# A change to a kernel

A Trainium2 kernel in raw Bass. Each change is traced through the code before it is run; then its result is given, and at the end why.

## The inputs

From the reference program:

~~~python
D_MODEL = 1024
BATCH = 1
SEQ = 1024
DEPTH = 2
N_HEADS_A = 8
HEAD_DIM = 64
WIDTH_A = N_HEADS_A * HEAD_DIM
N_IDX_HEADS = 8
IDX_DIM = 32
TOPK_MAX = 256
Q_BLOCK = 128
IDX_SCALE = (N_IDX_HEADS ** -0.5) * (IDX_DIM ** -0.5)
N_GROUPS_B = 8
GROUP_DIM_B = 64
WIDTH_B = N_GROUPS_B * GROUP_DIM_B
CHUNK = 128
IN_SPLITS = (WIDTH_A, HEAD_DIM, HEAD_DIM, N_IDX_HEADS * IDX_DIM, IDX_DIM, N_IDX_HEADS, WIDTH_B, WIDTH_B)
IN_WIDTH = WIDTH_A + 2 * HEAD_DIM + N_IDX_HEADS * IDX_DIM + IDX_DIM + N_IDX_HEADS + 2 * WIDTH_B
CONV_WIDTH = 31
D_FF = 4 * D_MODEL
ROPE_THETA = 10000.0
EPS = 1e-6
N_EVEN = (DEPTH + 1) // 2
N_ODD = DEPTH // 2
kernel_name = "hybrid_dsa_gmlp_conformer_block"
_drawn_inputs = setup_inputs
def setup_inputs(seed: int = 0) -> dict:
    key = jax.random.key(seed)
    ks = jax.random.split(key, 24)
    f32 = jnp.float32
    nrm = lambda k, shape, scale: jax.random.normal(k, shape, f32) * scale
    gain = lambda k, shape: 1.0 + 0.05 * jax.random.normal(k, shape, f32)
    x = jax.random.normal(ks[0], (BATCH, SEQ, D_MODEL), f32)
    offs = jax.random.randint(ks[1], (BATCH, 1), 0, 1024, dtype=jnp.int32)
    positions = (offs + jnp.arange(SEQ, dtype=jnp.int32)[None, :]).astype(jnp.int32)
    return {
        "x": x,
        "positions": positions,
        "ev_g_norm": gain(ks[2], (N_EVEN, D_MODEL)),
        "ev_w_in": nrm(ks[3], (N_EVEN, D_MODEL, IN_WIDTH), D_MODEL ** -0.5),
        "ev_g_q": gain(ks[4], (N_EVEN, HEAD_DIM)),
        "ev_g_k": gain(ks[5], (N_EVEN, HEAD_DIM)),
        "ev_g_kidx": gain(ks[6], (N_EVEN, IDX_DIM)),
        "ev_g_vb": gain(ks[7], (N_EVEN, WIDTH_B)),
        "ev_w_s": nrm(ks[8], (N_EVEN, N_GROUPS_B, CHUNK, CHUNK), 0.5 * CHUNK ** -0.5),
        "ev_b_s": 1.0 + nrm(ks[9], (N_EVEN, N_GROUPS_B, CHUNK), 0.05),
        "ev_w_out": nrm(ks[10], (N_EVEN, WIDTH_A + WIDTH_B, D_MODEL), (WIDTH_A + WIDTH_B) ** -0.5),
        "od_g_norm": gain(ks[11], (N_ODD, D_MODEL)),
        "od_w_pw1": nrm(ks[12], (N_ODD, D_MODEL, 2 * D_MODEL), D_MODEL ** -0.5),
        "od_w_dw": nrm(ks[13], (N_ODD, CONV_WIDTH, D_MODEL), CONV_WIDTH ** -0.5),
        "od_b_dw": nrm(ks[14], (N_ODD, D_MODEL), 0.01),
        "od_g_conv": gain(ks[15], (N_ODD, D_MODEL)),
        "od_w_pw2": nrm(ks[16], (N_ODD, D_MODEL, D_MODEL), D_MODEL ** -0.5),
        "ff_g_norm": gain(ks[17], (DEPTH, D_MODEL)),
        "ff_w1": nrm(ks[18], (DEPTH, D_MODEL, D_FF), D_MODEL ** -0.5),
        "ff_w2": nrm(ks[19], (DEPTH, D_FF, D_MODEL), 0.5 * D_FF ** -0.5),
    }
def setup_inputs(seed=0):
    import zlib
    import numpy as np
    out = dict(_drawn_inputs(seed))
    spreads = {}
    factors = {'ev_g_q': 8.0,
     'ev_g_k': 8.0,
     'ev_g_kidx': 5.064,
     'ev_g_vb': 7.143,
     'od_b_dw': 6.855,
     'ev_b_s': 4.107,
     'od_g_norm': 3.249,
     'od_g_conv': 3.043}
    for name, (base, spread) in spreads.items():
        noise = np.random.default_rng([zlib.crc32(name.encode()), seed]).standard_normal(out[name].shape)
        drawn = base * np.exp(spread * noise) if base else spread * noise
        out[name] = __import__('jax').numpy.asarray(drawn.astype(out[name].dtype))
    for name, factor in factors.items():
        out[name] = (out[name] * factor).astype(out[name].dtype)
    return out
~~~

## The kernel

This version passes the check below. Parts that the changes do not touch are left out, as marked.

~~~python
from contextlib import ExitStack
import numpy as np
import concourse.bass as bass
from concourse import mybir
ALU = mybir.AluOpType
ACT = mybir.ActivationFunctionType
F32 = mybir.dt.float32
F32R = mybir.dt.float32r
I32 = mybir.dt.int32
BF16 = mybir.dt.bfloat16
AX_X = mybir.AxisListType.X
P = 128
# ... lines 13 to 15 left out
HALF = 512
# ... lines 17 to 40 left out
STAGES = [("wout", 0, WOUT, 8), ("ff0", 0, FF0, 64), ("wout", 1, WOUT, 8), ("pw1", 0, PW1, 16),
          ("ff0", 1, FF0, 64), ("pw1", 1, PW1, 16),
# ... lines 43 to 47 left out
    _n += _count
NUNIT = _n
AHEAD = 3
NORM_AT, Q_AT = (3, 2), 6
CAT_AT = ((2, 5), (1, 4))
LAST_CAT_AT = 7
def cats_at(half, a):
    t, h = a // 8, a % 8
    found = [(t - 1, g) for g in range(2) if h == CAT_AT[half][g] and t % 4]
    if h == LAST_CAT_AT and t % 4 == 3:
        found.append((t, 0))
    return found
IN_FLIGHT = (4, 2)
KEYS_TURN = {(5, 3): 0, (6, 1): 1, (6, 7): 2, (7, 6): 3, (19, 1): 4, (20, 1): 5, (21, 1): 6, (22, 1): 7}
QI_TURN = {(7, 2): 2, (8, 6): 3, (20, 7): 4, (24, 0): 5}
LOGIT_PLAN = {8: 4, 9: 4, 10: 4, 11: 4, **{at: 3 for at in range(21, 31)}, 31: 2}
LATE = 6
QI_LATE = {25: 6, 27: 7}
TOPK_PLAN = {11: 1, 12: 1, 13: 1, 14: 1, 15: 1, 18: 1, 24: 1, 25: 1}
TOPK_BESIDE = (12, 13, 14, 15, 20, 21, 22, 23)
LEFT_OUT = P // 8
assert sum(TOPK_PLAN.values()) + len(TOPK_BESIDE) == LEFT_OUT
TOPK_ALONE = (26, 26, 27, 27, 28, 29, 30)
TOPK_BEHIND = [4 * LEFT_OUT + 2 * n for n in range(len(TOPK_ALONE), ROUNDS - LEFT_OUT)]
TOPK_HEADS = [n in (12, 14, 15, 16, 17, 18, 20, 21, 22) for n in range(64)]
assert sum(TOPK_HEADS) == len(TOPK_BEHIND)
STEPS_01 = 2 * (LEFT_OUT + ROUNDS)
KEY_TILES = (4, 5, 6, 7)
BY_SIGN = (6, 7)
KEY_BITS = 31
# ... lines 78 to 85 stand in the diff
X_SQUARES = {9: (0, 1), 10: (2, 3, 4), 11: (5, 6, 7)}
SPATIAL_AT = {(14, -1): 0, (15, -1): 1, (16, -1): 2, (19, -1): 3, (26, 0): 4, (27, 2): 5, (28, 2): 6, (29, -1): 7}
Q_FIRST = (29, -1)
SLOTS_AT = {(29, 2): 0, (29, 5): 1, (30, 0): 2, (30, 3): 3, (30, 6): 4, (31, 0): 5, (31, 3): 6, (31, 6): 7}
QI_ROTATE = {4: 2, 6: 3, 19: 4, 20: 5, 27: 6, 28: 7}
Q_ROTATE = {8: 0, 11: 1, 29: 2, 31: 3}
LOGIT_TILES = [(t, h, c0, min(c0 + HALF, P * (t + 1))) for t in range(2, 8) for h in range(IH)
               for c0 in range(0, P * (t + 1), HALF)]
def chunk_of(s):
    return ORDER[s // 16][s // 4 % 4]
def processed(s):
    return {3: 4, 4: 3}.get(s, s)
def step_of(c, t):
    return 16 * (t // 4) + 4 * ORDER[t // 4].index(c) + t % 4
def turned_at(half, a):
    if a in (32, 33, 34) and half:
        return 32 if a == 32 else None
    b = a - 2 if half else a - 1 if a <= HEADS else a - 3
    first = 32 * half if half or a <= HEADS else HEADS
    return b if first <= b < 32 * half + 32 else None
def summed_at(half, a):
    if a in (34, 35) and half:
        return 32 if a == 34 else None
    b = a - 3 if half else a - 2 if a <= HEADS + 1 else a - 4
    first = 32 * half if half or a <= HEADS + 1 else HEADS
    return b if first <= b < 32 * half + 32 else None
def slots_of(half):
    return range(32 * half, 32 * half + 36 - half)
def units_behind(s):
    return {0: (s + 4, s + 5), 1: (s + 5,), 2: (s + 5,), 3: ()}[s % 4] if 4 <= s < NSTEP - 4 else ()
# ... lines 116 to 126 left out
def transposition_groups():
    groups = []
    for s in range(NSTEP):
        for _, _, kind, t in events(s):
            if kind in ("k", "qi"):
                groups += [(kind, t, g) for g in range(1 + (kind == "qi"))]
    for half in range(2):
# ... lines 134 to 146 left out
    return {key: n for n, key in enumerate(groups)}
# ... lines 148 to 152 left out
UPS = {("ff0", 0): 0, ("ff0", 1): 32, ("ff1", 0): 64, ("ff1", 1): 64 + 8 * SOLO}
# ... lines 154 to 174 left out
def loads_of(m):
    return [n for n, load in enumerate(W_LOADS) if load[0] == m]
# ... lines 177 to 187 left out
CONV_IN = {("ff0", 1): "conv0", ("ff1", 0): "conv1"}
# ... lines 189 to 228 left out
def build(nc, x_t, positions, inv_freq, weights, gains, g_head, g_vb, w_s, b_s, w_dw, out_t):
    with ExitStack() as ctx:
        base = (nc.sbuf_base + 31) // 32 * 32
        def put(name, at, shape, dt=F32):
            size = int(np.prod(shape[1:])) * 4
            return nc.alloc_sbuf_tensor_at(name, shape, dt, offset=base + at), at + size
        KB = 1024
        h_buf, _ = put("h_buf", 0, [P, 2, KT, HALF], F32R)
        hid_buf, _ = put("hid_buf", 32 * KB, [P, 2, KT, HALF], F32R)
        first_p, _ = put("first_p", 32 * KB, [P, 2, KT, HALF])
        w_buf, _ = put("w_buf", 64 * KB, [P, 2, KT, HALF], F32R)
        raw, _ = put("raw", 96 * KB, [P, 2, KT, P])
        xt0, _ = put("xt0", 104 * KB, [P, KT, HALF])
        xt1, _ = put("xt1", 120 * KB, [P, KT, HALF])
# ... lines 243 to 249 left out
        pos_i, _ = put("pos_i", at_pos, [P, 8], I32)
# ... lines 251 to 253 left out
        for half in range(2):
# ... lines 255 to 261 left out
        q_tok, _ = put("q_tok", 120 * KB, [P, 8, HEADS, HD])
        x_in, _ = put("x_in", 120 * KB, [P, KT, HALF])
# ... lines 264 to 279 left out
        early, _ = put("early", a, [P, 2, KT, P])
        qi_t6, _ = put("qi_t6", a, [P, IH, P], F32R)
        qi_t7, _ = put("qi_t7", 120 * KB, [P, IH, P], F32R)
        late_tmp, _ = put("late_tmp", 124 * KB, [P, 2, HALF])
# ... lines 284 to 292 left out
        gain, a = put("gain", a, [P, 6, KT])
        gh, at_half = put("gh", a, [P, HD + 2 * KH])
        minus_half, end_half = put("minus_half", at_half, [P, HEADS])
        wdw, a = put("wdw", a, [P, KT, CONV])
        assert end_half <= a
        small, a = put("small", a, [P, 176])
        at_sums = a
        sq_ring, a = put("sq_ring", a, [P, 2, HALF])
        sq_sum, a = put("sq_sum", a, [P, HALF])
        again = a
        qi_t0, a = put("qi_t0", again, [P, IH, P], F32R)
        qi_t1, _ = put("qi_t1", at_sums, [P, IH, P], F32R)
        qi_t = [None, None, qi_t0, qi_t1, qi_t0, qi_t1, qi_t6, qi_t7]
        qi_stack, a = put("qi_stack", a, [P, IH, 3, ID], F32R)
        ws, a = put("ws", a, [P, GROUPS, P])
        rope_tables, a = put("rope_tables", a, [P, 2, 8, KH])
        sin, cos = rope_tables[:, 0], rope_tables[:, 1]
        ki_t, a = put("ki_t", a, [P, SEQ], F32R)
        late_rope, _ = put("late_rope", a, [P, HALF])
        gvb, a = put("gvb", a, [P, HALF])
        end_z = a
        a_tok0, _ = put("a_tok0", again, [P, HALF])
        rms_bc, a = put("rms_bc", again, [P, HALF])
        tri_up, _ = put("tri_up", a, [P, P])
        diag_buf, a = put("diag_buf", a, [P, HALF])
        at_t_ring = a
        t_ring, a = put("t_ring", a, [P, 2, HALF])
        mask2, _ = put("mask2", a, [P, 3 * P])
        s_ring, a = put("s_ring", a, [P, 2, HALF])
        conv_bc, a = put("conv_bc", a, [P, HALF])
# ... lines 323 to 329 stand in the diff
        b_f32, _ = put("b_f32", 0, [P, 2, KT, HALF])
        pair_hid, _ = put("pair_hid", 32 * KB, [P, 2, KT, HALF])
        h_second, _ = put("h_second", 136 * KB, [P, KT, HALF])
        h_first, at = put("h_first", 136 * KB + KT * (CONV - 1 + HALF) * 4, [P, KT, HALF])
        b_kept, at = put("b_kept", at, [P, 4, HALF])
        w_more, at = put("w_more", at_t_ring, [P, 2, 2, 4, P])
        w_sum, _ = put("w_sum", at, [P, 2, 2, 4, P])
        w_kept, _ = put("w_kept", at_sums, [P, 2, 2, 4, P])
        q_t1 = nc.alloc_sbuf_tensor_at("q_t1", [P, HEADS, P], F32R, offset=base + at_t_ring)
        q_t = [q_t0, q_t1]
        assert max(a + 2 * KB, end_z) + base <= nc.sbuf_usable_end, (a, end_z)
        x_kept = nc.dram_tensor("x_kept", (P, KT, HALF), F32)
        diag = diag_buf[:]
        def yflat(k, at):
            return y_buf[:, k, bass.ds(at, HALF)]
        def scaled_tap(n):
            return (tap_early if n < sum(PW1_POOL) else u_ring)[:, n % 2]
# ... lines 347 to 358 stand in the diff
        top8 = [small[:, 28:36], small[:, 36:44]]
        row_sum = [small[:, 44:52], small[:, 52:60]]
        neg_max = small[:, 60:64]
        r_inv = small[:, 64:72]
        vsum = small[:, 72:74]
        st_k = small[:, 74:78].rearrange("p (a b) -> p a b", a=2)
        r_k = pool_var[:, 4:8].rearrange("p (a b) -> p a b", a=2)
        r_v = pool_var[:, 8:10]
        w_idx = [small[:, 80 + 8 * n:88 + 8 * n] for n in range(4)]
        r_q = small[:, 112:176].rearrange("p (t h) -> p t h", t=8)
        w_tile = [raw[:, n].rearrange("p (a k) n -> p a k n", a=2) for n in range(2)] + [w_more[:, n] for n in range(2)]
        x_slot = [[x_in[:, k] for k in range(KT)],
                  [x_in[:, 4 + k] for k in range(4)] + [b_tok[:, k, :] for k in range(4, KT)]]
        def sem(name):
            return ctx.enter_context(nc.semaphore(name))
        consts_in = sem("consts_in")
        rope_in = sem("rope_in")
        far_up = sem("far_up")
        early_in = [sem("early_in0"), sem("early_in1")]
        consts_up = sem("consts_up")
        rope_up = sem("rope_up")
        rope_arg = sem("rope_arg")
        x_in_full = [sem(f"x_in_full{n}") for n in range(KT)]
        gains_in = sem("gains_in")
        ws_up = sem("ws_up")
        qi_done = sem("qi_done")
        q_done = sem("q_done")
        landed = [sem("landed0"), sem("landed1")]
        hi_up = sem("hi_up")
        first_lo = sem("first_lo")
# ... lines 389 to 430 left out
        key_counted = sem("key_counted")
# ... lines 432 to 467 left out
        PREP = {name: n for n, name in enumerate(PREPS)}
        STATS = ["z0", "z1", "ff0_0", "pw1_0", "ff0_1", "conv0", "pw1_1", "ff1_0", "conv1", "ff1_1"]
        STAT = {name: n for n, name in enumerate(STATS)}
        BCS = [s for s in STATS if s[0] != "z"]
        BC = {name: n for n, name in enumerate(BCS)}
        OPERAND = {("ff0", 0): (h_buf, hid_buf), ("pw1", 0): (h_buf, None), ("ff0", 1): (hid_buf, h_buf),
# ... lines 474 to 489 left out
        def logits_of(a, n):
            if a < 32:
                return psum[:, logit_banks(a), 0:n]
            return psum[:, logit_banks(a):logit_banks(a) + 2, :].rearrange("p b n -> p (b n)")[:, 0:n]
# ... lines 494 to 504 left out
        def relu_of(n):
            if n < LOGITS[4]:
                return psum[:, logit_bank(n), :]
# ... lines 508 to 517 left out
        def product_bank(g):
            return psum[:, g % 4 + (4 if term_of(g) in (A12, S1, S4) else 0), :]
# ... lines 520 to 549 left out
        def _(sp):
# ... lines 551 to 629 left out
            for n, (m, block_index, late) in enumerate(W_LOADS):
# ... lines 631 to 651 left out
        def _(pe):
# ... lines 653 to 656 left out
            def sums_by_token(sums, bank=7):
                for j in range(HT):
                    mm = nc.tensor.matmul(psum[:, bank, j:j + 1], sums[:, j * P:(j + 1) * P], ones[:, 0:1],
                                          start=True, stop=True)
                mm.then_inc(stat_up, 1)
            def broadcast_rms():
                mm = nc.tensor.matmul(psum[:, 7, :], ones[:], diag, start=True, stop=True)
                mm.then_inc(stat_bc, 1)
            def transpose_group(key, parts):
# ... lines 666 to 671 left out
                for dst, src in parts(psum[:, 4 + n % 3, :]):
# ... lines 673 to 675 left out
            nc.tensor.matmul(psum[:, 6, 0:P], ones[:], tri[:], start=True, stop=True).then_inc(far_up, 1)
            def project(s):
# ... lines 678 to 692 left out
                acc = psum[:, bank_of(s), 0:n]
# ... lines 694 to 715 left out
            def index_logits(n):
# ... lines 717 to 723 left out
                nc.tensor.matmul(psum[:, logit_bank(n), 0:c1 - c0], qi_t[t][0:3 * ID, h, :], ki_t[0:3 * ID, c0:c1],
                                 start=True, stop=True).then_inc(logit_up, 1)
            def spatial(t):
# ... lines 727 to 731 left out
                for g in range(GROUPS):
                    mm = nc.tensor.matmul(psum[:, 7, g * GD:(g + 1) * GD], ws[:, g, :], qz[:, g * GD:(g + 1) * GD],
# ... lines 734 to 763 left out
            def scores(a):
# ... lines 765 to 782 left out
                for c0 in range(0, P * (t + 1), HALF):
                    c1 = max(min(c0 + HALF, P * (t + 1)), c0 + 2 * P)
                    dst = psum[:, logit_banks(a) + c0 // HALF, 0:c1 - c0]
# ... lines 786 to 799 left out
            def values(a):
# ... lines 801 to 806 left out
                for b in range(t + 1):
                    mm = nc.tensor.matmul(psum[:, 7, h * HD:(h + 1) * HD], slot(pt_buf, a, P * (t + 1))[:, b * P:(b + 1) * P],
# ... lines 809 to 826 left out
            def gated_half(m, slot):
                pe.wait_ge(lo_up, 32 + m + 1)
                cols = slice(slot * P, (slot + 1) * P)
                for k in range(4, KT):
                    products(psum[:, slot, :], w_buf[:, 0, k, cols], w_buf[:, 1, k, cols],
# ... lines 832 to 843 left out
            def unit(m, slot, operand, ready=None, ready_at=0, logits=()):
# ... lines 845 to 847 left out
                for k in range(KT):
# ... lines 849 to 851 left out
                    mm = products(psum[:, slot, :], w_buf[:, 0, k, cols], w_buf[:, 1, k, cols],
# ... lines 853 to 857 left out
            def attended_half(m, slot, logits=()):
                cols = slice(slot * P, (slot + 1) * P)
                for k in range(4):
                    mm = products(psum[:, slot, :], w_buf[:, 0, k, cols], w_buf[:, 1, k, cols],
# ... lines 862 to 892 left out
            def mlp(stage, half, operand, hidden):
# ... lines 894 to 896 left out
                for q in chunks_of(stage):
# ... lines 898 to 903 left out
                    if q == 3 and (stage, half) == ("ff0", 0):
# ... lines 905 to 913 left out
                    elif q == 3 and (stage, half) == ("ff0", 1):
                        after = conv_rms_jobs(0)
                    units(down, 8, hidden, hid_lo, CREDIT + ups + 8 * q, after)
            for name, half, _, count in STAGES:
# ... lines 918 to 930 left out
                elif name in ("ff0", "ff1"):
# ... lines 932 to 959 left out
        def _(pool):
# ... lines 961 to 973 left out
            def split_lo(w, src, dst_hi, dst_lo, done=lo_up):
                pool.wait_ge(hi_up, w + 1)
                nc.gpsimd.tensor_tensor(dst_lo, src, dst_hi.bitcast(F32), ALU.subtract).then_inc(done, 1)
            chain = [3]
            def link(ins):
                chain[0] += 1
                ins.then_inc(pool_chain, 1)
                pool.wait_ge(pool_chain, chain[0])
# ... lines 982 to 985 left out
            def rope(x, t, heads, d):
# ... lines 987 to 995 left out
                T(x[:, :, 0:h], x[:, :, 0:h], other[:, :, 0:h], ALU.subtract)
                link(T(x[:, :, h:d], x[:, :, h:d], other[:, :, h:d], ALU.add))
            def index_queries(s, t):
# ... lines 999 to 1007 left out
                T(qi_stack[:, :, 1, :], q, qi_stack[:, :, 0, :].bitcast(F32), ALU.subtract).then_inc(qi_done, 1)
# ... lines 1009 to 1094 left out
            def mlp(stage, half, hidden):
                first, ups = FIRST[stage, half], UPS[stage, half]
                for q in chunks_of(stage):
                    def hidden_lo(i, r):
# ... lines 1099 to 1101 left out
                        nc.gpsimd.tensor_tensor(flat(hidden, 1, k), s_ring[:, r % 2],
                                                flat(hidden, 0, k).bitcast(F32), ALU.subtract).then_inc(hid_lo, 1)
# ... lines 1104 to 1113 left out
            def swish_lo(half, dst):
                def job(i, r):
# ... lines 1116 to 1118 left out
                    nc.gpsimd.tensor_tensor(flat(dst, 1, k), v_ring[:, r % 2], flat(dst, 0, k).bitcast(F32),
                                            ALU.subtract).then_inc(act_lo, 1)
                return job
            for name, half, _, count in STAGES:
                first = FIRST[name, half]
                if name in ("ff0", "ff1"):
# ... lines 1125 to 1156 left out
        def _(act):
            chain = [0]
            def link(ins):
                chain[0] += 1
                ins.then_inc(act_chain, 1)
                act.wait_ge(act_chain, chain[0])
# ... lines 1163 to 1192 left out
            def evacuate(s):
                half, c, j = s // 16, chunk_of(s), s % 4
                t = 4 * half + j
                src, r = psum[:, bank_of(s), 0:CHUNK_COLS[c]], r_tok[:, t:t + 1]
# ... lines 1197 to 1199 left out
                if c == KV:
# ... lines 1201 to 1206 left out
                    keys = src[:, K0:QI0].rearrange("p (a d) -> p a d", a=2)
                    for n, (at, d) in enumerate(((0, HD // 2), (HD // 2, ID // 2))):
                        nc.scalar.activation(junk[:, n * HD:n * HD + 2 * d].rearrange("p (a d) -> p a d", a=2),
                                             keys[:, :, at:at + d], ACT.Square, scale=r,
                                             accum_out=st_k[:, t % 2, n:n + 1])
# ... lines 1212 to 1223 left out
                else:
# ... lines 1225 to 1228 left out
                    nc.scalar.activation(src, qz[:], ACT.Square, accum_out=vsum[:, t % 2:t % 2 + 1]
                                         ).then_inc(z_read, 1)
            def keys_out(t):
                act.wait_ge(tr_up, TR["k", t, 0] + 1)
                bank, cols = psum[:, 4 + TR["k", t, 0] % 3, :], slice(t * P, (t + 1) * P)
# ... lines 1234 to 1236 left out
            def index_queries_out(t):
                for g in range(2):
# ... lines 1239 to 1246 left out
                    nc.scalar.copy(qi_t[t][0:3 * ID, 4 * g:4 * g + 4, :].rearrange("p h n -> p (h n)"),
                                   psum[0:3 * ID, 4 + n % 3, :]).then_inc(tr_read, 1)
            def relu(n):
# ... lines 1250 to 1257 left out
                nc.scalar.activation(relu_of(n)[:, 0:c1 - c0], psum[:, logit_bank(n), 0:c1 - c0], ACT.Relu
# ... lines 1259 to 1267 left out
            def bank_out(key, dst, rows=slice(0, P), cols=HALF):
                n = TR[key]
                act.wait_ge(tr_up, n + 1)
                return nc.scalar.copy(dst, psum[rows, 4 + n % 3, 0:cols])
            def cat(t, g):
                j, n = t % 4, TR["cat", t, g]
                act.wait_ge(tr_up, n + 1)
                nc.scalar.copy(hid_buf[:, 0, branch_rows(g), j * P:(j + 1) * P],
                               psum[:, 4 + n % 3, :].rearrange("p (k n) -> p k n", k=4)).then_inc(cat_hi, 1)
                act.wait_ge(cat_hi, 2 * t + g + 1)
                act.sem_inc(tr_read, 1)
            def queries(t):
                for g in range(2):
# ... lines 1281 to 1283 left out
                    nc.scalar.copy(dst, psum[:, 4 + n % 3, :].rearrange("p (h n) -> p h n", h=4)).then_inc(tr_read, 1)
            def attention_slot(a, half=0):
                slots = IN_FLIGHT[half]
                t, h = a // 8, a % 8
                if a < 32 * half + 32:
# ... lines 1289 to 1302 left out
                    nc.scalar.activation(slot(p_buf, a, n), logits, ACT.Exp, bias=bias_of(a), scale=-1.0,
                                         accum_out=row_sum[t % 2][:, h:h + 1]).then_inc(exp_up, 1)
# ... lines 1305 to 1410 left out
                def job(i, r):
                    for j in jobs:
                        if j:
                            j(i, r)
                return job
            def conv_squares(half):
                def job(i, r):
                    k = 4 * i + r
                    act.wait_ge(conv_step, CONV * KT)
                    act.wait_ge(conv_sum, CREDIT + k - 1)
                    nc.scalar.activation(v_ring[:, r % 2], flat(c_buf, None, k), ACT.Square).then_inc(conv_sq, 1)
                def late_job(i, r):
                    done = sum(SQUARED_AT[1][:4 * i + r])
                    for n in range(done, done + SQUARED_AT[1][4 * i + r]):
                        ct = SQUARED[1][n]
                        if ct in ON_POOL:
                            act.wait_ge(conv_pool, POOL_TAPS.index((ON_POOL[ct] - 1, ct)) + 1)
                        else:
                            act.wait_ge(conv_step, taps_before(1) + CONV_ORDER[1].index((CONV - 1, ct)) + 1)
                        act.wait_ge(conv_sum, CREDIT + 8 + n - 1)
                        nc.scalar.activation(v_ring[:, n % 2], flat(c_buf, None, ct), ACT.Square).then_inc(conv_sq, 1)
                return late_job if half else job
            def key_unit(unit):
                if unit == 0:
                    act.wait_ge(key_signs_up, 1)
                    for t in BY_SIGN:
                        nc.scalar.activation(score[t][:], score[t][:], ACT.Copy,
                                             scale=key_sign[:, t - 4:t - 3]).then_inc(key_signed, 1)
                for n in range(keys_before(unit), keys_before(unit + 1)):
                    act.wait_ge(key_next, n + 1)
                    if n == 0:
                        act.wait_ge(key_signed, len(BY_SIGN))
                    for z, t in enumerate(BY_SIGN):
                        nc.scalar.activation(key_marks[z], score[t][:],
                                             ACT.Sign, bias=key_cand[:, t - 4:t - 3].bitcast(F32), scale=-1.0,
                                             accum_out=key_count[:, t - 4:t - 3]).then_inc(key_counted, 1)
            def mlp(stage, half, hidden, following):
                first, ups = FIRST[stage, half], UPS[stage, half]
                for q in chunks_of(stage):
                    def hidden_hi(i, r):
                        k = 4 * i + r
                        n = ups + 8 * q + k
                        act.wait_ge(unit_read, first + 16 * q + k + 1)
                        act.wait_ge(hid_lo, CREDIT + n - 1)
                        nc.scalar.activation(s_ring[:, r % 2], t_ring[:, r % 2], ACT.Square).then_inc(squared, 1)
                        wait_apart(act, squared, CREDIT + n + 1, passed_s)
                        nc.scalar.activation(flat(hidden, 0, k), s_ring[:, r % 2], ACT.Copy).then_inc(hid_hi, 1)
                    squares = None
                    if q == SOLO - 1 and (stage, half) == ("ff1", 0):
                        act.wait_ge(act_lo, CREDIT + 8)
                        squares = conv_squares(1)
                    if q == 0 and (stage, half) == ("ff1", 0):
                        done = sum(PW1_POOL + PW2_POOL)
                        units(first, 8, hidden_hi, taps=FF1_POOL[:8], taps_from=done)
                        units(first + 8, 8, taps=FF1_POOL[8:], taps_from=done + sum(FF1_POOL[:8]))
# ... lines 1466 to 1472 stand in the diff
                    late = q == SOLO - 1 and (stage, half) == ("ff1", 0)
                    units(first + 16 * q, 8, both(hidden_hi, squares), unrolled=late)
                    job = None
                    if q == chunks_of(stage)[-1]:
                        if (stage, half) == ("ff0", 0):
                            queries(4)
                        down = first + 16 * q + 8
                        job = both(final(down, half, *following) if following else None,
                                   swish(1, hid_buf) if (stage, half) == ("ff1", 0) else None)
                    units(first + 16 * q + 8, 8, job, last=(q == SOLO - 1 and (stage, half) == ("ff1", 1)))
            def keep_second(i, r):
                k = 4 * i + r
                nc.scalar.activation(h_second[:, k, :], flat(xt[1], None, k), ACT.Copy, scale=gflat(G_FF1, k)
                                     ).then_inc(h_second_up, 1)
            for name, half, _, count in STAGES:
                first = FIRST[name, half]
                if (name, half) == ("wout", 0):
                    attention(0)
                if (name, half) == ("wout", 1):
                    attention(1)
                if name == "wout" and half == 0:
                    prepare = final(first, half, "ff0_0", G_FF0, h_buf)
                    for m in range(9):
                        if m < 8:
                            split_main(m + AHEAD, (m + AHEAD) % 4, 15 + (m + AHEAD) // 2)
                            relu(late_logits(m)[0])
                        if m:
                            prepare((m - 1) // 4, (m - 1) % 4)
                        if m < 8:
                            for n in late_logits(m)[1:]:
# ... lines 1503 to 1528 left out
                else:
                    if (name, half) == ("ff0", 1):
# ... lines 1531 to 1533 left out
                    mlp(name, half, OPERAND[name, half][1],
                        {("ff0", 1): ("pw1_1", G_OD, hid_buf)}.get((name, half)))
# ... lines 1536 to 1596 left out
        def _(dve):
            V = nc.vector
            chain = [0]
            def link(ins):
                chain[0] += 1
                ins.then_inc(dve_chain, 1)
                dve.wait_ge(dve_chain, chain[0])
            def rsqrt(dst, v, n):
                y, a = st_y[:, 0:n], st_a[:, 0:n]
                link(V.tensor_scalar(y.bitcast(I32), v.bitcast(I32), 1, None, ALU.logical_shift_right))
                link(V.tensor_scalar(y.bitcast(I32), y.bitcast(I32), -1.0, float(0x5F3759DF), ALU.mult, ALU.add))
# ... lines 1608 to 1612 left out
            def rms_of(name, dst):
                dve.wait_ge(stat_up, STAT[name] + 1)
                link(V.tensor_scalar(st_v[:, 0:HT], psum[:, 7, 0:HT], 1.0 / D, EPS, ALU.mult, ALU.add))
# ... lines 1616 to 1623 left out
            def rms_spread(name, dst):
                dve.wait_ge(stat_bc, BC[name] + 1)
                link(V.tensor_copy(dst[:], psum[:, 7, :]))
            def clear_sum():
                link(V.memset(sq_sum[:], 0.0))
            def prep_low(n, k, src, dst, g):
                dve.wait_ge(prep_hi, n + 1)
                V.scalar_tensor_tensor(out=flat(dst, 1, k), in0=src, scalar=gflat(g, k),
                                       in1=flat(dst, 0, k).bitcast(F32), op0=ALU.mult, op1=ALU.subtract
# ... lines 1633 to 1638 left out
            def add_x_squares(half, k):
# ... lines 1640 to 1643 left out
                acc, square = psum[:, 7, :], (tmp if half else sq_ring)[:, k % 2]
# ... lines 1645 to 1652 left out
            def rms_x(half):
# ... lines 1654 to 1656 left out
                V.tensor_scalar(st_v, psum[:, 2 if half else 7, 0:HT], 1.0 / D, EPS, ALU.mult, ALU.add).then_inc(x_var, 1)
            dve.sem_inc(conv_sum, CREDIT)
            dve.wait_ge(far_up, 1)
            link(V.scalar_tensor_tensor(out=far[:], in0=tri[:], scalar=1 / NEG, in1=psum[:, 6, 0:P],
# ... lines 1661 to 1663 left out
            V.tensor_tensor(wb[:, 1, :, cols], src, wb[:, 0, :, cols].bitcast(F32), ALU.subtract).then_inc(second_lo, 1)
# ... lines 1665 to 1685 left out
            link(V.tensor_scalar(turns, turns, MAGIC, None, ALU.subtract))
# ... lines 1687 to 1696 left out
            def process_keys(s, t, n):
# ... lines 1698 to 1702 left out
                for m, at in enumerate((slice(0, HD // 2), slice(HD // 2, KH))):
# ... lines 1704 to 1711 left out
                V.tensor_tensor(y[:, 0], y[:, 0], other[:, 0], ALU.subtract)
# ... lines 1713 to 1721 left out
                for stack, src, end in stacks:
                    d = src.shape[2]
                    ins = V.tensor_tensor(stack[:, 2:end], src[:, None].broadcast_to([P, end - 2, 2, d]),
                                          stack[:, 0:end - 2].bitcast(F32), ALU.subtract)
# ... lines 1726 to 1738 left out
            def gate_v(t):
                dve.wait_ge(spat_up, t + 1)
                groups = psum[:, 7, :].rearrange("p (g d) -> p g d", g=GROUPS)
                link(V.tensor_tensor(groups, groups, bs[:][:, :, None].broadcast_to([P, GROUPS, GD]), ALU.add))
                V.tensor_tensor(b_tok[:, t, :], b_tok[:, t, :], psum[:, 7, :], ALU.mult).then_inc(spat_used, 1)
            def index_scores(n):
# ... lines 1745 to 1747 left out
                sums = psum[:, 6:8, :].rearrange("p b n -> p (b n)") if t >= LATE else scores
# ... lines 1749 to 1755 left out
                if n + 1 == LOGITS[t + 1]:
                    dve.wait_ge(logit_used, n + 1)
                    last = scores[:, P * t:P * (t + 1)]
                    if t == 2:
                        link(V.tensor_tensor(last, last, far[:], ALU.subtract))
# ... lines 1761 to 1768 left out
                wait_apart(dve, topk_step, done + 1 + z, passed_v)
                V.match_replace(out=s, in_to_replace=top8[z], in_values=s, imm_value=TAKEN).then_inc(topk_step, 1)
            def topk(tiles, done):
                for step in (topk_maxima, topk_take):
                    for z in range(len(tiles)):
                        step(z, tiles, done)
            def topk_in_parts(tiles, done):
                return [lambda step=step, z=z: step(z, tiles, done)
                        for step in (topk_maxima, topk_take) for z in range(len(tiles))]
            def start_keys():
                for z, t in enumerate(KEY_TILES):
                    link(V.tensor_scalar(key_tmp[:, 0:P * (t + 1)], score[t][:], 0.0, 0.0, ALU.is_ge, ALU.add,
                                         accum_out=key_count[:, z:z + 1]))
                link(V.tensor_scalar(key_sign, key_count, TOPK - 0.5, 2.0, ALU.is_gt, ALU.mult))
                V.tensor_scalar(key_sign, key_sign, 1.0, None, ALU.subtract).then_inc(key_signs_up, 1)
                dve.wait_ge(key_signs_up, 1)
                for z, t in enumerate(KEY_TILES):
                    n = P * (t + 1)
                    V.tensor_scalar(key_less[:, z:z + 1], key_sign[:, z:z + 1], (n + 1) / 2 - TOPK, -(n + 1) / 2,
                                    ALU.mult, ALU.add)
                    V.tensor_scalar(key_over[:, z:z + 1], key_sign[:, z:z + 1], float(n + 1 - 2 * TOPK), -1.0,
                                    ALU.mult, ALU.add)
                    V.tensor_scalar(key_base[:, z:z + 1], key_sign[:, z:z + 1], n / 2, TOPK - n / 2, ALU.mult, ALU.add)
                V.tensor_scalar(key_turned, key_sign, -0.5, 0.5, ALU.mult, ALU.add)
                for z, t in enumerate(KEY_TILES):
                    if t not in BY_SIGN:
                        V.tensor_scalar(score[t][:], score[t][:], key_sign[:, z:z + 1], None, ALU.mult)
                link(V.memset(key_cand.bitcast(F32), 2.0))
                dve.sem_inc(key_next, 1)
            def next_cand(n, zs):
                bit, after = 1 << (KEY_BITS - 1 - n), (1 << (KEY_BITS - 1 - n)) >> 1
                if zs.start:
                    dve.wait_ge(key_counted, len(BY_SIGN) * (n + 1))
                    link(V.tensor_tensor(key_gap[:, zs], key_count[:, zs], key_over[:, zs], ALU.subtract))
                    link(V.tensor_scalar(key_cut[:, zs], key_gap[:, zs], 0.0, float(bit), ALU.is_gt, ALU.mult))
                else:
                    link(V.tensor_scalar(key_cut[:, zs], key_count[:, zs], 0.0, float(bit), ALU.is_lt, ALU.mult))
                link(V.scalar_tensor_tensor(out=key_cand[:, zs], in0=key_cut[:, zs], scalar=after, in1=key_cand[:, zs],
                                            op0=ALU.bitwise_xor, op1=ALU.bitwise_xor))
                if zs.start:
                    dve.sem_inc(key_next, 1)
            def count_keys(z, bound, counts):
                t = KEY_TILES[z]
                marks = key_tmp[:].bitcast(BF16)[:, SEQ * (z % 2):SEQ * (z % 2) + P * (t + 1)]
                return V.tensor_scalar(marks, score[t][:], bound, key_less[:, z:z + 1], ALU.is_ge,
                                       ALU.add, accum_out=counts[:, z:z + 1])
            def key_bit(n):
                if n:
                    next_cand(n - 1, slice(2, 4))
                for z in range(2):
                    ins = count_keys(z, key_cand[:, z:z + 1].bitcast(F32), key_count)
                link(ins)
                next_cand(n, slice(0, 2))
            def key_values():
                next_cand(KEY_BITS - 1, slice(2, 4))
                cand = key_cand.bitcast(F32)
                link(V.scalar_tensor_tensor(out=key_low, in0=cand, scalar=SMALLEST, in1=cand, op0=ALU.is_ge, op1=ALU.mult))
                link(V.scalar_tensor_tensor(out=key_high, in0=key_low, scalar=NEXT_UP, in1=key_low, op0=ALU.mult, op1=ALU.add))
                for z in range(len(KEY_TILES)):
                    ins = count_keys(z, key_high[:, z:z + 1], key_count)
                    if z % 2:
                        link(ins)
                link(V.tensor_tensor(key_gap, key_high, key_low, ALU.subtract))
                link(V.tensor_scalar(key_reach, key_count, 0.0, None, ALU.is_ge))
                link(V.tensor_tensor(key_at, key_reach, key_gap, ALU.mult))
                link(V.tensor_tensor(key_at, key_at, key_low, ALU.add))
                V.tensor_tensor(key_value, key_at, key_sign, ALU.mult)
                link(V.tensor_tensor(key_count, key_count, key_less, ALU.subtract))
            def select_keys(z):
                t = KEY_TILES[z]
                n, one = P * (t + 1), slice(z, z + 1)
                s, ties, ranks = score[t][:], key_tmp[:, 0:n], psum[:, 4:6, :].rearrange("p b n -> p (b n)")[:, 0:n]
                tie = [key_tie[:, at:at + 1] for at in range(4)]
                if t in BY_SIGN:
                    dve.wait_ge(key_counted, len(BY_SIGN) * KEY_BITS)
                link(V.tensor_scalar(ties, s, key_at[:, one], BIG, ALU.is_equal, ALU.mult))
                V.tensor_scalar(s, s, key_sign[:, one], key_value[:, one], ALU.mult, ALU.is_le)
                link(V.tensor_tensor_scan(ranks, ties, ties, 0.0, ALU.add, ALU.max))
                link(V.tensor_scalar(tie[0], ranks[:, n - 1:n], 1 / BIG, None, ALU.mult))
                V.scalar_tensor_tensor(out=tie[1], in0=tie[0], scalar=key_reach[:, one], in1=key_count[:, one],
                                       op0=ALU.mult, op1=ALU.subtract)
                link(V.tensor_scalar(tie[2], tie[0], key_turned[:, one], key_base[:, one], ALU.mult, ALU.add))
                link(V.scalar_tensor_tensor(out=tie[3], in0=tie[1], scalar=key_sign[:, one], in1=tie[2], op0=ALU.mult,
# ... lines 1852 to 1854 left out
                V.scalar_tensor_tensor(out=s, in0=s, scalar=BIG, in1=ties, op0=ALU.mult, op1=ALU.subtract
                                       ).then_inc(key_done, 1)
                dve.wait_ge(key_done, z + 1)
            def key_unit(unit):
# ... lines 1859 to 1862 left out
                if unit in KEYS_DONE_AT:
                    if KEYS_DONE_AT[unit] == 0:
                        key_values()
                    select_keys(KEYS_DONE_AT[unit])
            def split_queries(t):
# ... lines 1868 to 1872 left out
                V.scalar_tensor_tensor(out=stack[:, :, 1, :], in0=q_tok[:, t], scalar=-(HD ** -0.5),
                                       in1=stack[:, :, 0, :].bitcast(F32), op0=ALU.mult, op1=ALU.subtract
                                       ).then_inc(q_split, 1)
            def cat(t, g):
# ... lines 1877 to 1879 left out
                V.tensor_tensor(hid_buf[:, 1, branch_rows(g), cols],
                                psum[:, 4 + n % 3, :].rearrange("p (k n) -> p k n", k=4),
                                hid_buf[:, 0, branch_rows(g), cols].bitcast(F32), ALU.subtract
                                ).then_inc(cat_lo, 1)
            def normalise(t):
# ... lines 1885 to 1887 left out
                V.tensor_tensor(a_tok_of(t)[:].rearrange("p (n d) -> p n d", n=HEADS),
                                psum[:, 7, :].rearrange("p (n d) -> p n d", n=HEADS),
# ... lines 1890 to 1900 left out
            def attention_slot(a, half=0):
# ... lines 1902 to 1907 left out
                if t >= 2:
                    V.tensor_tensor_reduce(out=slot(s_buf, a, n), in0=logits,
                                           in1=(mask2 if t == 2 else score[t])[:], scale=1.0,
                                           scalar=-NEG, op0=ALU.add, op1=ALU.min, accum_out=m
# ... lines 1912 to 1928 left out
            for s in range(NSTEP):
# ... lines 1930 to 1946 left out
                alone = [4 * LEFT_OUT + 2 * n for n, at in enumerate(TOPK_ALONE) if at == s]
# ... lines 1948 to 1992 left out
            def add_residual(first, half):
                def job(i, r):
# ... lines 1995 to 2001 left out
                    V.tensor_tensor(x, x, psum[:, r, :], ALU.add).then_inc(unit_read, 1)
# ... lines 2003 to 2008 left out
            def convolve(half, first_step, end_step):
                for n in range(first_step, end_step):
                    k, ct = CONV_ORDER[half][n]
                    acc, before = psum[:, CONV_BANK + BANK_OF_TILE[half][ct], :], tap_before_in_bank(half, n)
# ... lines 2013 to 2050 left out
            def low_activations(v, z):
                dve.wait_ge(b_hi, 2 * v + z + 1)
                at = b_tiles(v, z)
                V.tensor_tensor(h_buf[:, 1, at, :], b_source(v, z), h_buf[:, 0, at, :].bitcast(F32), ALU.subtract
                                ).then_inc(b_lo, 1)
            def low_weights(m):
                dve.wait_ge(w_hi, m + 1)
                V.tensor_tensor(w_pair(m, 1), w_source(m), w_pair(m, 0).bitcast(F32), ALU.subtract).then_inc(w_lo, 1)
            def sum_weights(m):
# ... lines 2060 to 2069 left out
                if term in (S1, S3):
                    ins = V.tensor_tensor(dst, tiles[0], tiles[1], ALU.add if term == S1 else ALU.subtract)
                elif term == S2:
                    ins = V.tensor_tensor(dst, dst, tiles[0], ALU.subtract)
                else:
                    ins = V.tensor_tensor(dst, tiles[0], dst, ALU.subtract)
                ins.then_inc(w_summed, 1)
            def normalise_inputs():
                dve.wait_ge(h_second_up, KT)
                for k in range(KT):
                    V.tensor_tensor(h_second[:, k, :], h_second[:, k, :], rms_bc[:], ALU.mult).then_inc(h_second_up, 1)
                dve.wait_ge(h_first_in, 16)
                for k in range(KT):
                    V.scalar_tensor_tensor(out=h_first[:, k, :], in0=h_first[:, k, :], scalar=gflat(G_FF1, k),
                                           in1=rms_kept[:], op0=ALU.mult, op1=ALU.mult).then_inc(h_first_up, 1)
            def mlp(stage, half, following):
                first, ups = FIRST[stage, half], UPS[stage, half]
                name = name_of(stage, half)
                conv = CONV_IN.get((stage, half))
                conv_half = int(half == 0)
                rms_diag(name)
                rms_spread(name, rms_bc)
                if (stage, half) == ("ff1", 0):
                    link(V.tensor_copy(rms_kept[:], rms_bc[:]))
                if (stage, half) == ("ff0", 1):
                    dve.wait_ge(y_up, CREDIT + 9)
                if conv:
                    dve.wait_ge(consts_in, CONSTS_IN + 16)
                    dve.wait_ge(y_up, CREDIT + 9 * (conv_half + 1))
                for q in chunks_of(stage):
                    up, down = first + 16 * q, first + 16 * q + 8
                    def relu_scaled(i, r):
                        k = 4 * i + r
                        n = ups + 8 * q + k
                        dve.wait_ge(unit_up, up + k + 1)
                        dve.wait_ge(squared, CREDIT + n - 1)
# ... lines 2106 to 2112 stand in the diff
                            else:
                                add_residual(down, half)((r - 8) // 4, r % 4)
                            key_unit(16 * q + r)
                        continue
                    if late and q == 0:
                        for r in range(16):
                            if r < 8:
                                relu_scaled(r // 4, r % 4)
                            else:
                                add_residual(down, half)((r - 8) // 4, r % 4)
                            done = FF1_FROM + sum(FF1_TAPS[:r])
                            convolve(1, done, done + FF1_TAPS[r])
                        continue
                    if conv and not late and q < 3:
                        for r in range(16):
                            done = 16 * q + r
                            if r < 8:
                                relu_scaled(r // 4, r % 4)
                            else:
                                add_residual(down, half)((r - 8) // 4, r % 4)
                            convolve(0, CONV * KT * done // CONV_UNITS, CONV * KT * (done + 1) // CONV_UNITS)
                        continue
                    if late:
                        link(V.memset(c_sum[:], 0.0))
                    if late:
                        squares = conv_squares(1)
                        for r in range(8):
                            relu_scaled(r // 4, r % 4)
                            done = FF1_FROM + sum(FF1_TAPS[:16 + r])
                            convolve(1, done, done + FF1_TAPS[16 + r])
# ... lines 2143 to 2150 left out
                    if q == chunks_of(stage)[-1]:
# ... lines 2152 to 2156 left out
                        if (stage, half) == ("ff0", 0):
# ... lines 2158 to 2181 left out
            for name, half, _, count in STAGES:
# ... lines 2183 to 2188 left out
                if name == "wout" and half == 0:
                    clear_sum()
                    residual, n0 = add_residual(first, half), KT * PREP["ff0_0"]
                    for m in range(9):
                        if m:
                            residual((m - 1) // 4, (m - 1) % 4)
                        for at, n in enumerate(late_logits(m) if m < 8 else range(4)):
# ... lines 2196 to 2218 left out
                elif name == "pw1":
                    rms_diag(f"pw1_{half}")
                    rms_spread(f"pw1_{half}", rms_bc)
                    def scale_pair(part):
                        def job(i, r):
# ... lines 2224 to 2226 left out
                            V.tensor_tensor((t_ring, s_ring)[r % 2][:, r // 2], psum[:, r, :], rms_bc[:], ALU.mult
# ... lines 2228 to 2244 left out
                else:
                    mlp(name, half, {("ff0", 1): ("pw1_1", G_OD, hid_buf)}.get((name, half)))
            def sum_activations(v, z):
# ... lines 2248 to 2266 left out
                V.tensor_tensor(dst, left, right, ALU.subtract).then_inc(b_sum, 1)
# ... lines 2268 to 2344 left out
~~~

## The check

Each version is built for the chip and then run in the instruction-level simulator with its race detector on. The run must end, and the outputs must be finite and agree with the reference within bounds. A version can fail by a data race, a semaphore race, a deadlock, NaN or inf, wrong values, a read of memory that it has not written, or a refusal by the build. The simulator fills memory that was never written with NaN and refuses most reads of bytes that still belong to an earlier tile.

## Change 1, to the kernel above

~~~diff
--- before.py
+++ after.py
@@ -78,8 +78,9 @@
 BIG = 2.0 ** 100
 SMALLEST = 2.0 ** -126
 NEXT_UP = 2.0 ** -24 * (1 + 2.0 ** -10)
-KEY_AT = [0] + [1 + (at % 5 == 4) for at in range(26)] + [0] * 5
-KEYS_DONE_AT = {27: 0, 28: 1, 29: 2, 30: 3}
+KEY_UNITS = 48
+KEY_AT = [0] + [int(at % 4 > 0) for at in range(42)] + [0] * 5
+KEYS_DONE_AT = {43: 0, 44: 1, 45: 2, 46: 3}
 assert sum(KEY_AT) == KEY_BITS
 def keys_before(unit):
     return sum(KEY_AT[:unit])
@@ -323,7 +324,7 @@
         c_sum, a = put("c_sum", a, [P, HALF])
         key_tmp, _ = put("key_tmp", a - 4 * KB, [P, SEQ])
         keys, at = put("keys", a, [P, 56])
-        key_bits, _ = put("key_bits", at, [P, 2, 4], I32)
+        key_bits, _ = put("key_bits", at, [P, 4], I32)
         tap_early, _ = put("tap_early", a, [P, 2, HALF])
         a_tok, a = put("a_tok", a, [P, HALF])
         rms_kept, _ = put("rms_kept", a, [P, HALF])
@@ -347,12 +348,13 @@
         def gflat(g, k):
             return gain[:, g, bass.ds(k, 1)]
         psum = nc.alloc_psum_tensor("psum", [P, 8, HALF], F32)
-        (key_sign, key_less, key_over, key_count, key_low, key_high, key_reach, key_gap, key_at, key_value, key_base,
-         key_turned) = (keys[:, 4 * n:4 * n + 4] for n in range(12))
+        (key_sign, key_less, key_over, key_low, key_high, key_reach, key_gap, key_at, key_value, key_base,
+         key_turned) = (keys[:, 4 * n:4 * n + 4] for n in range(11))
+        key_count, key_cut = psum[:, 7, HALF - 8:HALF - 4], psum[:, 7, HALF - 4:HALF].bitcast(I32)
         key_tie = keys[:, 48:56]
         key_marks = [psum[:, 4 + 2 * z:6 + 2 * z, :].rearrange("p b n -> p (b n)")[:, 0:P * (t + 1)]
                      for z, t in enumerate(BY_SIGN)]
-        key_cand, key_cut = key_bits[:, 0], key_bits[:, 1]
+        key_cand = key_bits[:]
         pos_f = small[:, 0:8]
         r_tok = small[:, 8:16]
         st_v, st_y, st_a = small[:, 16:20], small[:, 20:24], small[:, 24:28]
@@ -1466,7 +1468,7 @@
                         continue
                     if q == 3 and (stage, half) == ("ff0", 1):
                         squares = conv_squares(0)
-                    if (stage, half) == ("ff0", 0) and q < 2:
+                    if (stage, half) == ("ff0", 0) and 16 * q < KEY_UNITS:
                         units(first + 16 * q, 8, both(hidden_hi, lambda i, r: key_unit(16 * q + 4 * i + r)), unrolled=True)
                         units(first + 16 * q + 8, 8, lambda i, r: key_unit(16 * q + 8 + 4 * i + r), unrolled=True)
                         continue
@@ -2106,7 +2108,7 @@
                         V.scalar_tensor_tensor(out=t_ring[:, r % 2], in0=psum[:, r, :], scalar=0.0, in1=rms_bc[:],
                                                op0=ALU.max, op1=ALU.mult).then_inc(unit_read, 1)
                     late = (stage, half) == ("ff1", 0)
-                    if (stage, half) == ("ff0", 0) and q < 2:
+                    if (stage, half) == ("ff0", 0) and 16 * q < KEY_UNITS:
                         for r in range(16):
                             if r < 8:
                                 relu_scaled(r // 4, r % 4)
~~~

### Trace

1. The hunks, in order.
   - Hunk 1 adds `KEY_UNITS = 48`, gives `KEY_AT` a new 48-entry pattern and moves `KEYS_DONE_AT` to units 43 to 46.
   - Hunk 2 shrinks `key_bits` from `[P, 2, 4]` to `[P, 4]`.
   - Hunk 3 drops `key_count` from the `keys` views, leaving 11 of them. It puts `key_count` at PSUM bank 7, columns 504 to 507, and `key_cut` at bank 7, columns 508 to 511 as int32. `key_cand` is now all of `key_bits`.
   - Hunk 4 (ACT) and hunk 5 (DVE) replace `q < 2` by `16 * q < KEY_UNITS`, so q = 0, 1, 2 run key units. The semaphores involved include `key_next` and `key_counted`.

2. Does the new schedule still do 31 bits, in order? `KEY_AT` has 1 + 42 + 5 = 48 entries. Of at = 0 to 41, the multiples of 4 are 0, 4, ..., 40, which is 11 values, so the sum is 42 - 11 = 31 = `KEY_BITS`. The assert holds. Unit 0 has `KEY_AT[0] = 0`, unit 1 has at = 0, which gives 0, and unit 2 carries bit 0. The last, bit 30, is at = 41, unit 42. Unit 43 calls `key_values()` with every bit done, then `select_keys(0)`, and unit 46 calls `select_keys(3)`. The counts close.

3. Do both engines call the same units? ACT calls `key_unit(16 * q + 4 * i + r)` and `key_unit(16 * q + 8 + 4 * i + r)`. DVE calls `key_unit(16 * q + r)` for r = 0 to 15. With q = 0, 1, 2 both run units 0 to 47. The printed special work of `ff0`, half 0 sits at q == 3 (PE) or at the last chunk (`queries(4)`), outside the new range. The body of DVE `key_unit` that calls `key_bit` is left out in part, so its exact placement is not visible.

4. Space and indices: 11 views of four columns end at column 44 of `keys`, and `key_tie` takes 48 to 56, so nothing overlaps. `key_bits` only shrinks. `key_cand` keeps shape `[P, 4]`; `next_cand` and ACT's bias slice it on that one free dimension, and `key_values` takes it whole. No fault here.

5. Are the new PSUM operands legal? The Trainium skill's PSUM page allows VectorE and ScalarE to write 4-byte dtypes in PSUM, and gives a VectorE instruction at most one tensor input from there.
   - `key_gap` takes `key_count` (PSUM) and `key_over` (SBUF).
   - The XOR step takes in0 = `key_cut` (PSUM) and in1 = `key_cand` (SBUF).
   - `key_count - key_less` has one PSUM input, and so does `tie[1]`, whose in0 is SBUF `tie[0]`.
   - Outputs are fp32 or int32, and `accum_out` is fp32.
   
   Nothing printed breaks those operand rules.

6. Who else uses bank 7, columns 504 to 511, while the key search runs? `key_marks` is `psum[:, 4 + 2 * z:6 + 2 * z, :]` flattened and cut to `P * (t + 1)`.
   - For z = 0, t = 6: banks 4 and 5, elements 0 to 895.
   - For z = 1, t = 7: banks 6 and 7, elements 0 to 1023, that is both banks whole.
   
   Column 504 of bank 7 is element 512 + 504 = 1016 of `key_marks[1]`. Elements 1016 to 1019 are `key_count` and 1020 to 1023 are `key_cut`. So the marks written for t = 7 cover all eight new columns. Before the change both names lay in SBUF, apart from the marks.

7. Does a semaphore keep the two engines apart? Bit 0 by hand:
   - `start_keys` ends with `dve.sem_inc(key_next, 1)`, so `key_next` = 1.
   - ACT, for n = 0, waits `key_next >= 1` and `key_signed >= 2`. It then issues Sign for t = 6 with `accum_out=key_count[:, 2:3]`, and Sign for t = 7 into all of banks 6 and 7 with `accum_out=key_count[:, 3:4]`.
   - DVE, in `key_bit(0)`, skips the first `next_cand`. It runs `count_keys` for z = 0 and z = 1 with `accum_out` in `key_count[:, 0:1]` and `key_count[:, 1:2]`. Then `link(ins)` waits only on `dve_chain`.
   - `next_cand(0, slice(0, 2))` reads `key_count[:, 0:2]` and writes and reads `key_cut[:, 0:2]`. It has `zs.start` = 0, so it takes no wait on `key_counted`.
   
   DVE therefore writes columns 504, 505, 508 and 509 while ACT may be writing the same columns as marks. No increment lies between the two.

8. A middle bit, n = 15: `key_bit(15)` calls `next_cand(14, slice(2, 4))`, which waits `key_counted >= 30` and then raises `key_next` to 16. That releases ACT for n = 15 (`key_next >= 16`), exactly as DVE goes on to `count_keys` and `next_cand(15, slice(0, 2))`. The handshake was built to let the two halves overlap. At n = 30 it is the same: `key_next` reaches 31, and DVE's next wait on `key_counted` (62) comes in `key_values`, after its own counts. All 31 bits have the unordered pair.

9. Could disjoint columns have saved it? No: the columns are shared, and the PSUM page says two engines in one bank and quadrant at once collide even at disjoint columns. ACT's accumulator write for t = 6 (column 506) would also meet DVE's writes in bank 7.

10. Is there a value fault even with lucky timing? Yes. Per bit, ACT writes the count of t = 6 into column 506, and its next Sign, for t = 7, overwrites element 1018, the same column, with a mark of -1, 0 or 1. The test `key_gap > 0` for t = 6 then uses a mark in place of a count, so the threshold is wrong. Column 507 comes from the t = 7 instruction's own accumulator; which of its two writes lands last there, the printed lines do not settle.

11. Other hazards: `ranks` in `select_keys` uses banks 4 and 5 and does not touch bank 7. `broadcast_rms` writes bank 7 before `rms_spread`; where `start_keys` is called relative to it is left out. Deadlock looks unlikely, as `key_next` and `key_counted` still go up by 1 and 2 per bit.

12. Weighing: two faults share one cause, the placement of `key_count` and `key_cut` in bank 7, inside `key_marks[1]`. The unordered accesses of ACT and DVE in bank 7 appear at the first bit, in unit 2. The wrong count for t = 6 shows only later. The run is expected to be stopped by the race detector over bank 7, with wrong values as the second candidate.

Verdict before the run: it fails with a data race (chance of passing: 2 in 100).

### Result

The version was refused by the build.

~~~text
ValueError: write operands 0 and 1 share memory, so the result would depend on the order in which a Rust body writes them, and this is refused (shapes [128, 1024] and [128, 1], byte strides [16384, 4] and [16384, 4])
~~~

## Trying a fix

Steps 6 and 10 found it. ACT's Sign for t = 7 writes `key_marks[1]`, [128, 1024], and `accum_out=key_count[:, 3:4]`, [128, 1], inside it; 16384 is a PSUM row's bytes. Marks occupy banks 4 to 7, products 0 to 3, so `key_count` and `key_cut` need SBUF.

~~~diff
--- before.py
+++ after.py
@@ -325,5 +325,5 @@
         key_tmp, _ = put("key_tmp", a - 4 * KB, [P, SEQ])
         keys, at = put("keys", a, [P, 56])
-        key_bits, _ = put("key_bits", at, [P, 4], I32)
+        key_bits, _ = put("key_bits", at, [P, 2, 4], I32)
         tap_early, _ = put("tap_early", a, [P, 2, HALF])
         a_tok, a = put("a_tok", a, [P, HALF])
@@ -351,9 +351,9 @@
         (key_sign, key_less, key_over, key_low, key_high, key_reach, key_gap, key_at, key_value, key_base,
          key_turned) = (keys[:, 4 * n:4 * n + 4] for n in range(11))
-        key_count, key_cut = psum[:, 7, HALF - 8:HALF - 4], psum[:, 7, HALF - 4:HALF].bitcast(I32)
+        key_count, key_cut = keys[:, 44:48], key_bits[:, 1]
         key_tie = keys[:, 48:56]
         key_marks = [psum[:, 4 + 2 * z:6 + 2 * z, :].rearrange("p b n -> p (b n)")[:, 0:P * (t + 1)]
                      for z, t in enumerate(BY_SIGN)]
-        key_cand = key_bits[:]
+        key_cand = key_bits[:, 0]
         pos_f = small[:, 0:8]
         r_tok = small[:, 8:16]
~~~

Columns 44 to 47 of `keys` lie between the eleven views and `key_tie`, and `key_bits` regains its old size, so marks, counts and cuts no longer share bytes or a bank. The 48-unit schedule stays. Its 31 bits end at unit 42, before `key_values` at 43. The remaining risk is a left-out user of `key_tmp`, `keys` or banks 4 to 7 during q = 2; the later stages printed do not suggest one. Chance of passing: 87 in 100.

The patched version passed the check.

The run confirms that the overlap is gone and that 48 units pass; the patched version was not run on a chip. The patch cures the fault and adds no wait. It gives up the PSUM placement of `key_count` and `key_cut`. For the refusal alone "need SBUF" is too strong: `key_marks` is another place to mend, since both marks fit banks 4 and 5 if the second Sign waits for the first. With `key_count` and `key_cut` left in bank 7, however, ACT's accumulator writes would still be unordered with DVE's accesses to that bank, which is the collision of step 9. Moving `key_cut` back alone would leave the refused pair as it was. Neither variant was run.

## Why change 1 failed

The rule that decides the case comes from the build's message: two write operands of one instruction may not share memory. It is applied to `out` and `accum_out` of one Sign call. Before the change the same Sign lines were protected because `key_count` was a slice of `keys` in SBUF, while the marks lay in PSUM.

On a chip. The build refuses this version, so no program exists and nothing reaches a chip.

The trace in hindsight. Step 10 reached the deciding pair and passed over it: "Column 507 comes from the t = 7 instruction's own accumulator; which of its two writes lands last there, the printed lines do not settle." It treated two overlapping outputs of one instruction as a question of values. Step 5 had closed operand legality with "Nothing printed breaks those operand rules" before step 6 worked out the overlap, and the check was not reopened. It tested dtypes and PSUM inputs, but never `out` against `accum_out`.

Step 12 then ranked the race first, although a refusal at build comes before any run. The unordered ACT and DVE accesses of steps 7 to 9 follow from the printed waits but were not run. The patched version does not have them: ACT's marks stay in banks 4 to 7, while `key_count` and `key_cut` lie in SBUF, where the two engines use different columns of `key_count` between handshakes. The overwritten count of t = 6 in step 10, also not run, is gone too.

To carry over. When an output of an instruction is moved or resized, an accumulator output included, intersect it with every other output of that instruction, for every tile, before looking at races between engines: this build refuses two write operands that share memory.
